# Winograd up-projection of both FFN layers: the per-pair body becomes a function, and the first weight set is finished before the FFN starts

A Trainium2 kernel in Tile, reviewed for correctness before it was run.

## The reference

~~~python
import jax, jax.numpy as jnp
from jax import lax
import numpy as np
D_MODEL = 1024
BATCH = 1
SEQ = 1024
DEPTH = 2
N_MIXERS = 2
N_MLA_LAYERS = (DEPTH + 1) // 2
N_GMLP_LAYERS = DEPTH // 2
MLA_HEADS = 8
QK_NOPE_DIM = 128
QK_ROPE_DIM = 64
V_HEAD_DIM = 128
Q_LORA_RANK = 384
KV_LORA_RANK = 256
ROPE_BASE = 10000.0
Q_BLOCK = 128
GMLP_CHUNK = 128
GMLP_HALF = 2 * D_MODEL
GMLP_GROUPS = 8
GMLP_GROUP_DIM = GMLP_HALF // GMLP_GROUPS
D_FF = 4 * D_MODEL
PLE_DIM = 256
NORM_EPS = 1e-6
MAX_POS_OFFSET = 4096
kernel_name = "hybrid_mla_chunked_gmlp_trunk"
def rms_norm(x, g):
    xf = x.astype(jnp.float32)
    y = xf * lax.rsqrt(jnp.mean(xf * xf, axis=-1, keepdims=True) + NORM_EPS)
    return (y * g.astype(jnp.float32)).astype(x.dtype)
def layer_norm(x, g, b):
    xf = x.astype(jnp.float32)
    mu = jnp.mean(xf, axis=-1, keepdims=True)
    xc = xf - mu
    y = xc * lax.rsqrt(jnp.mean(xc * xc, axis=-1, keepdims=True) + NORM_EPS)
    return (y * g.astype(jnp.float32) + b.astype(jnp.float32)).astype(x.dtype)
def rope_cos_sin(positions):
    inv_freq = ROPE_BASE ** (-(jnp.arange(0, QK_ROPE_DIM, 2, dtype=jnp.float32) / QK_ROPE_DIM))
    ang = positions.astype(jnp.float32)[..., None] * inv_freq
    return jnp.cos(ang), jnp.sin(ang)
def apply_rope(x, cos, sin):
    x1, x2 = jnp.split(x.astype(jnp.float32), 2, axis=-1)
    return jnp.concatenate([x1 * cos - x2 * sin, x2 * cos + x1 * sin], axis=-1).astype(x.dtype)
def mla_mixer(hn, cos, sin, w_down, q_lora_g, kv_lora_g, w_uq, w_ukv,
              q_nope_g, q_rope_g, k_nope_g, k_rope_g, w_out):
    B, S, _ = hn.shape
    H = MLA_HEADS
    lat = hn @ w_down
    c_q, c_kv, k_rope = jnp.split(lat, [Q_LORA_RANK, Q_LORA_RANK + KV_LORA_RANK], axis=-1)
    c_q = rms_norm(c_q, q_lora_g)
    c_kv = rms_norm(c_kv, kv_lora_g)
    q = (c_q @ w_uq).reshape(B, S, H, QK_NOPE_DIM + QK_ROPE_DIM)
    q_nope, q_rope = jnp.split(q, [QK_NOPE_DIM], axis=-1)
    kv = (c_kv @ w_ukv).reshape(B, S, H, QK_NOPE_DIM + V_HEAD_DIM)
    k_nope, v = jnp.split(kv, [QK_NOPE_DIM], axis=-1)
    q_nope = rms_norm(q_nope, q_nope_g)
    q_rope = apply_rope(rms_norm(q_rope, q_rope_g), cos[:, :, None], sin[:, :, None])
    k_nope = rms_norm(k_nope, k_nope_g)
    k_rope = apply_rope(rms_norm(k_rope, k_rope_g), cos, sin)
    scale = (QK_NOPE_DIM + QK_ROPE_DIM) ** -0.5
    outs = []
    for j in range(S // Q_BLOCK):
        q0 = j * Q_BLOCK
        kend = q0 + Q_BLOCK
        s = (jnp.einsum('bqhd,bkhd->bhqk', q_nope[:, q0:kend], k_nope[:, :kend])
             + jnp.einsum('bqhr,bkr->bhqk', q_rope[:, q0:kend], k_rope[:, :kend]))
        s = s.astype(jnp.float32) * scale
        causal = jnp.arange(kend)[None, :] <= (q0 + jnp.arange(Q_BLOCK))[:, None]
        s = jnp.where(causal, s, -jnp.inf)
        pr = jax.nn.softmax(s, axis=-1).astype(v.dtype)
        outs.append(jnp.einsum('bhqk,bkhd->bqhd', pr, v[:, :kend]))
    o = jnp.concatenate(outs, axis=1).reshape(B, S, H * V_HEAD_DIM)
    return o @ w_out
def gmlp_mixer(hn, w_in, ln_g, ln_b, w_s, b_s, w_out):
    B, S, _ = hn.shape
    z = jax.nn.gelu(hn @ w_in)
    u, v = jnp.split(z, 2, axis=-1)
    v = layer_norm(v, ln_g, ln_b)
    v = v.reshape(B, S // GMLP_CHUNK, GMLP_CHUNK, GMLP_GROUPS, GMLP_GROUP_DIM)
    mask = jnp.tril(jnp.ones((GMLP_CHUNK, GMLP_CHUNK), dtype=w_s.dtype))
    ws = w_s * mask
    sv = jnp.einsum('gts,bnsgd->bntgd', ws, v) + b_s.T[None, None, :, :, None]
    y = u * sv.reshape(B, S, GMLP_HALF)
    return y @ w_out
def setup_inputs(seed: int = 0) -> dict:
    key = jax.random.key(seed)
    ks = iter(jax.random.split(key, 40))
    def nrm(shape, scale):
        return jax.random.normal(next(ks), shape, dtype=jnp.float32) * scale
    def gain(shape):
        return 1.0 + nrm(shape, 0.02)
    nA, nB, D = N_MLA_LAYERS, N_GMLP_LAYERS, D_MODEL
    x = nrm((BATCH, SEQ, D), 1.0)
    p = nrm((DEPTH, BATCH, SEQ, PLE_DIM), 1.0)
    offs = jax.random.randint(next(ks), (BATCH, 1), 0, MAX_POS_OFFSET, dtype=jnp.int32)
    positions = offs + jnp.arange(SEQ, dtype=jnp.int32)[None, :]
    down_w = Q_LORA_RANK + KV_LORA_RANK + QK_ROPE_DIM
    return {
        "x": x,
        "p": p,
        "positions": positions,
        "norm_mix": gain((DEPTH, D)),
        "norm_ffn": gain((DEPTH, D)),
        "norm_ple": gain((DEPTH, D)),
        "mla_w_down": nrm((nA, D, down_w), D ** -0.5),
        "mla_q_lora_g": gain((nA, Q_LORA_RANK)),
        "mla_kv_lora_g": gain((nA, KV_LORA_RANK)),
        "mla_w_uq": nrm((nA, Q_LORA_RANK, MLA_HEADS * (QK_NOPE_DIM + QK_ROPE_DIM)), Q_LORA_RANK ** -0.5),
        "mla_w_ukv": nrm((nA, KV_LORA_RANK, MLA_HEADS * (QK_NOPE_DIM + V_HEAD_DIM)), KV_LORA_RANK ** -0.5),
        "mla_q_nope_g": gain((nA, QK_NOPE_DIM)),
        "mla_q_rope_g": gain((nA, QK_ROPE_DIM)),
        "mla_k_nope_g": gain((nA, QK_NOPE_DIM)),
        "mla_k_rope_g": gain((nA, QK_ROPE_DIM)),
        "mla_w_out": nrm((nA, MLA_HEADS * V_HEAD_DIM, D), 0.5 * (MLA_HEADS * V_HEAD_DIM) ** -0.5),
        "gmlp_w_in": nrm((nB, D, 2 * GMLP_HALF), D ** -0.5),
        "gmlp_ln_g": gain((nB, GMLP_HALF)),
        "gmlp_ln_b": nrm((nB, GMLP_HALF), 0.02),
        "gmlp_w_s": nrm((nB, GMLP_GROUPS, GMLP_CHUNK, GMLP_CHUNK), GMLP_CHUNK ** -0.5),
        "gmlp_b_s": 1.0 + nrm((nB, GMLP_GROUPS, GMLP_CHUNK), 0.1),
        "gmlp_w_out": nrm((nB, GMLP_HALF, D), 0.5 * GMLP_HALF ** -0.5),
        "ffn_w_up": nrm((DEPTH, D, D_FF), D ** -0.5),
        "ffn_w_down": nrm((DEPTH, D_FF, D), 0.5 * D_FF ** -0.5),
        "ple_w_gate": nrm((DEPTH, D, D), D ** -0.5),
        "ple_w_proj": nrm((DEPTH, PLE_DIM, D), PLE_DIM ** -0.5),
    }
def reference(x, p, positions, norm_mix, norm_ffn, norm_ple,
              mla_w_down, mla_q_lora_g, mla_kv_lora_g, mla_w_uq, mla_w_ukv,
              mla_q_nope_g, mla_q_rope_g, mla_k_nope_g, mla_k_rope_g, mla_w_out,
              gmlp_w_in, gmlp_ln_g, gmlp_ln_b, gmlp_w_s, gmlp_b_s, gmlp_w_out,
              ffn_w_up, ffn_w_down, ple_w_gate, ple_w_proj):
    cos, sin = rope_cos_sin(positions)
    h = x
    for i in range(DEPTH):
        hn = rms_norm(h, norm_mix[i])
        j = i // N_MIXERS
        if i % N_MIXERS == 0:
            mix = mla_mixer(hn, cos, sin, mla_w_down[j], mla_q_lora_g[j], mla_kv_lora_g[j],
                            mla_w_uq[j], mla_w_ukv[j], mla_q_nope_g[j], mla_q_rope_g[j],
                            mla_k_nope_g[j], mla_k_rope_g[j], mla_w_out[j])
        else:
            mix = gmlp_mixer(hn, gmlp_w_in[j], gmlp_ln_g[j], gmlp_ln_b[j],
                             gmlp_w_s[j], gmlp_b_s[j], gmlp_w_out[j])
        h = h + mix
        hn = rms_norm(h, norm_ffn[i])
        h = h + jnp.square(jax.nn.relu(hn @ ffn_w_up[i])) @ ffn_w_down[i]
        hn = rms_norm(h, norm_ple[i])
        h = h + jax.nn.sigmoid(hn @ ple_w_gate[i]) * (p[i] @ ple_w_proj[i])
    return h
_first_inputs = setup_inputs
def setup_inputs(seed=0):
    import zlib
    import numpy as np
    out = dict(_first_inputs(seed))
    spreads = {}
    factors = {'norm_mix': 8.0,
     'norm_ffn': 3.982,
     'norm_ple': 8.0,
     'mla_q_lora_g': 8.0,
     'mla_kv_lora_g': 8.0,
     'mla_q_nope_g': 8.0,
     'mla_q_rope_g': 8.0,
     'mla_k_nope_g': 8.0,
     'mla_k_rope_g': 8.0,
     'gmlp_ln_g': 8.0,
     'gmlp_ln_b': 8.0}
    for name, (base, spread) in spreads.items():
        noise = np.random.default_rng([zlib.crc32(name.encode()), seed]).standard_normal(out[name].shape)
        drawn = base * np.exp(spread * noise) if base else spread * noise
        out[name] = __import__('jax').numpy.asarray(drawn.astype(out[name].dtype))
    for name, factor in factors.items():
        out[name] = (out[name] * factor).astype(out[name].dtype)
    return out
_narrow_inputs = setup_inputs
def setup_inputs(seed=0):
    out = dict(_narrow_inputs(seed))
    wider = {'norm_ple': 12.0, 'gmlp_ln_g': 3.8, 'gmlp_ln_b': 3.84, 'gmlp_b_s': 4.32}
    for name, times in wider.items():
        mean = out[name].mean()
        out[name] = (mean + times * (out[name] - mean)).astype(out[name].dtype)
    return out
_drawn_inputs = setup_inputs
def setup_inputs(seed=0):
    import zlib
    import numpy as np
    out = dict(_drawn_inputs(seed))
    spreads = {}
    factors = {}
    for name, (base, spread) in spreads.items():
        noise = np.random.default_rng([zlib.crc32(name.encode()), seed]).standard_normal(out[name].shape)
        drawn = base * np.exp(spread * noise) if base else spread * noise
        out[name] = __import__('jax').numpy.asarray(drawn.astype(out[name].dtype))
    for name, factor in factors.items():
        out[name] = (out[name] * factor).astype(out[name].dtype)
    return out
~~~

## The kernel before

This version read memory that it had not written, or went out of bounds:

~~~text
RuntimeError: Attempt to read data for psum tensor f0u1g_6389 (id: 378) accessed memory that's potentially conflicting with
  - wo16_6103 (line 49, id: 371)
~~~

Parts that the change does not touch are left out, as marked.

~~~python
from contextlib import ExitStack
import concourse.bass as bass
import concourse.tile as tile
from concourse import mybir
from concourse.masks import make_identity
from concourse._compat import with_exitstack
F32 = mybir.dt.float32
F32R = mybir.dt.float32r
BF16 = mybir.dt.bfloat16
I32 = mybir.dt.int32
AF = mybir.ActivationFunctionType
ALU = mybir.AluOpType
AX = mybir.AxisListType
P = 128
T = 1024
D = 1024
KT = D // P
NB = T // P
H = 8
ND = 128
RD = 64
QL = 384
KL = 256
LAT = QL + KL + RD
FF = 4096
GH = 2048
EPS = 1e-6
SCALE = (ND + RD) ** -0.5
NEG = -1e30
QB, PB = 2, 2
LEAD = 304
LNEXP = "natural_log_exp_and_others"
HALF_PI = 1.5707963267948966
TWO_PI = 6.283185307179586
@with_exitstack
def trunk(ctx: ExitStack, tc: tile.TileContext, I, out):
    nc = tc.nc
    V, S, G, PE = nc.vector, nc.scalar, nc.gpsimd, nc.tensor
    const = ctx.enter_context(tc.tile_pool(name="const", bufs=1))
    pa = ctx.enter_context(tc.tile_pool(name="pa", bufs=2))
    ph = ctx.enter_context(tc.tile_pool(name="ph", bufs=8))
    pw = ctx.enter_context(tc.tile_pool(name="pw", bufs=8))
    pr = ctx.enter_context(tc.tile_pool(name="pr", bufs=3))
    pt = ctx.enter_context(tc.tile_pool(name="pt", bufs=4))
    pb = ctx.enter_context(tc.tile_pool(name="pb", bufs=1))
    ps = ctx.enter_context(tc.tile_pool(name="ps", bufs=2, space=bass.MemoryType.PSUM))
    pd = ctx.enter_context(tc.tile_pool(name="pd", bufs=1, space=bass.MemoryType.DRAM))
    def psg(name):
        return ps.tile([P, 1024], F32, tag="g", name=name, bufs=2)
    def pso(name):
        return ps.tile([P, 512], F32, tag="o", name=name, bufs=4)
    def tmp(name, shape=None, dt=F32):
        return pt.tile(shape or [P, 1024], dt, tag="t", name=name)
# ... lines 54 to 57 left out
    idf = const.tile([P, P], F32, name="idf")
    make_identity(nc, idf)
    onesr = const.tile([P, P], F32R, name="onesr")
    epst = const.tile([P, 1], F32, name="epst")
# ... lines 62 to 65 left out
    G.memset(const.tile([P, LEAD], F32, name="lead"), 0.0)
    NG = 3 * 2 * KT + 2
    gT = const.tile([P, NG], F32, name="gT")
    gqk = const.tile([P, 1], F32, name="gqk")
    def gains_in(pool, parts, name, eng):
        nr = sum(n for _, n in parts)
        raw = pool.tile([nr, P], F32, name=f"graw{name}")
# ... lines 73 to 77 left out
    def gains_turn(raw, nr, c0):
        gps = pso(f"gps{c0}")
        PE.transpose(gps[:, :nr], raw, idf[:nr, :nr])
        V.tensor_copy(gT[:, c0:c0 + nr], gps[:, :nr])
# ... lines 82 to 89 left out
    def load_block(w, k0, f0, nk=4, nf=256):
        cnt[0] += 1
        i = cnt[0]
        raw = pr.tile([P, nk, nf], F32, tag="raw", name=f"raw{i}")
        nc.sync.dma_start(raw, w[k0 * P:(k0 + nk) * P, f0:f0 + nf].rearrange("(k p) f -> p k f", p=P))
        hi = pw.tile([P, nk, nf], F32R, tag="w", name=f"wh{i}")
        lo = pw.tile([P, nk, nf], F32R, tag="w", name=f"wl{i}")
        split(hi, lo, raw)
        return hi, lo
    def load_packed(w, k0, f0, nk, nf):
        cnt[0] += 1
        i = cnt[0]
        raw = pr.tile([P, nk, nf], F32, tag="raw", name=f"raw{i}")
        nc.sync.dma_start(raw, w[k0 * P:(k0 + nk) * P, f0:f0 + nf].rearrange("(k p) f -> p k f", p=P))
        both = pw.tile([P, 2, nk, nf], F32R, tag="w", name=f"wb{i}")
# ... lines 105 to 107 left out
    CS = [slice(0, 512), slice(512, T)]
    def gemm(blocks, rhs, f, name, seq=False, only=None):
        if only is not None:
            acc = {only: pso(name)}
            units = [(acc[only], CS[only])]
            csets = [(only,)]
        else:
# ... lines 115 to 119 left out
            else:
                acc = [pso(f"{name}_{c}") for c in range(2)]
                units = [(acc[c], CS[c]) for c in range(2)]
            csets = [(0,), (1,)] if seq else [(0, 1)]
# ... lines 124 to 136 left out
    class Norm:
        def __init__(self, name, gains):
            self.name, self.g = name, gains
            self.hn = [[None, None] for _ in range(KT)]
            self.n = [0, 0]
            self.acc = self.rb = self.r = None
            self.shl, self.st = {}, {}
        def add(self, k, c, hk):
            self.add_split(k, c, hk)
            self.add_square(k, c, hk)
        def add_split(self, k, c, hk):
            n = f"{self.name}_{k}{c}"
            hi = phn.tile([P, 512], F32R, tag="hn", name=f"{n}h")
            lo = phn.tile([P, 512], F32R, tag="hn", name=f"{n}l")
            S.activation(hi, hk, AF.Copy, scale=self.g[k])
            V.scalar_tensor_tensor(lo, hk, self.g[k], f32(hi), op0=ALU.mult, op1=ALU.subtract)
            self.hn[k][c] = (hi, lo)
        def add_square(self, k, c, hk):
            n = f"{self.name}_{k}{c}"
            if self.acc is None:
                self.acc = pb.tile([P, T], F32, tag="acc", name=f"{self.name}_acc")
# ... lines 158 to 165 left out
        def halve(self, c):
            acc = self.acc[:, CS[c]]
            shl = tmp(f"{self.name}{c}_shl", [P, 2, 512], F32R)
            self.last = S.copy(shl[:, 0], acc)
            V.tensor_tensor(shl[:, 1], acc, f32(shl[:, 0]), op=ALU.subtract)
            self.shl[c] = shl
        def sums(self, c, st):
            if c not in self.shl:
                self.halve(c)
            shl = self.shl[c]
            mm(st, onesr, shl[:, 0], True, False)
            mm(st, onesr, shl[:, 1], False, True)
            self.st[c] = st
        def roots(self, *chunks):
            if self.rb is None:
                self.rb = pb.tile([P, T], F32, tag="rb", name=f"{self.name}_rb")
            with tc.issue_after(self.last.ins):
                table = S.preload_act_table_set(LNEXP)
            for c in chunks:
                rb, st = self.rb[:, CS[c]], self.st[c]
                with tc.issue_after(table.ins):
                    S.activation(rb, st, AF.Ln, bias=epst, scale=1.0 / D)
                vr = tmp(f"{self.name}{c}_vr", [P, 2, 512])
                v, rr = vr[:, 0], vr[:, 1]
                S.activation(v, st, AF.Identity, bias=epst, scale=1.0 / D)
                S.activation(rb, rb, AF.Exp, scale=-0.5)
                S.activation(rr, rb, AF.Square)
                V.scalar_tensor_tensor(v, v, -0.5, rr, op0=ALU.mult, op1=ALU.mult)
                V.scalar_tensor_tensor(rb, v, 1.5, rb, op0=ALU.add, op1=ALU.mult)
        def finish(self, c, st):
            self.sums(c, st)
            self.roots(c)
        def tokens(self, c, pp=None):
            if self.r is None:
                self.r = const.tile([P, NB], F32, tag="rtok", name=f"{self.name}_r")
            if pp is None:
                pp = pso(f"{self.name}_tok{c}")
            for b in range(4):
                PE.transpose(pp[:, b * P:(b + 1) * P], self.rb[:, (c * 4 + b) * P:(c * 4 + b + 1) * P], idf)
            V.tensor_copy(self.r[:, c * 4:c * 4 + 4], pp.rearrange("p (b q) -> p b q", q=P)[:, :, 0])
    class NormX(Norm):
        def __init__(self, name, gains, place, early):
# ... lines 208 to 211 left out
            self.hpark = pd.tile([KT, P, T], F32, name=f"{name}_hpark")
# ... lines 213 to 216 left out
        def add_pair(self, q, h):
            n = f"{self.name}_{q}"
            u = [tmp(f"{n}u{e}", [P, 2, 512]) for e in range(2)]
            for e in range(2):
                S.activation(u[e].rearrange("p c t -> p (c t)"), h[2 * q + e], AF.Copy, scale=self.g[2 * q + e])
            a = tmp(f"{n}a", [P, 2, 512])
            b = pw.tile([P, 2, 512], F32, tag="w", name=f"{n}b")
# ... lines 224 to 237 left out
            for e in range(2):
                k = 2 * q + e
                if self.acc is None:
                    self.acc = pb.tile([P, T], F32, tag="acc", name=f"{self.name}_acc")
# ... lines 242 to 253 left out
    def part(pool, tag, shape, name, idx):
        if name not in tiles:
            tiles[name] = pool.tile(shape, F32R, tag=tag, name=name)
        return tiles[name][:, idx]
    def single(name, c, q):
        return tuple(phn.tile([P, 512], F32R, tag="hn", name=f"{name}{c}{q}{x}") for x in "hl")
# ... lines 260 to 270 left out
    def wino_weights(w, f0):
# ... lines 272 to 274 left out
        for j in range(2):
            r = pr.tile([P, 4, 256], F32, tag="raw", name=f"{name}r{j}")
# ... lines 277 to 280 left out
        sa, sb = (ph.tile([P, 2, 4, 128], F32, tag="h", name=f"{name}s{x}") for x in "ab")
# ... lines 282 to 293 left out
        for what in ("A12", "A11", "S1", "S2", "S4", "S3", "A22"):
            wslot[0] = (wslot[0] + 1) % 12
            pool, tag = (ph, "h") if wslot[0] % 12 < 4 else (pw, "w")
            t = pool.tile([P, 2, 4, 128], F32R, tag=tag, name=f"{name}{what}")
# ... lines 298 to 306 left out
    PRODUCTS = [("B21", "y"), ("B11", "x"), ("T1", "z"), ("T2", "x"), ("B22", "z"), ("T3", "x"), ("T4", "x")]
    OPENS = {0, 1, 2}
    def product_x(o, t, xs, first, qs=range(4)):
        for q in qs:
            hi, lo = xs[q]
            wh, wl = t[:, 0, q], t[:, 1, q]
            st = first and q == 0
            for l, r, x, y in ((wh, hi, st, False), (wh, lo, False, False), (wl, hi, False, q == 3)):
                PE.matmul(o, l, r, start=x, stop=y, skip_group_check=not first)
    def wino_up(w, F, nrm, first, nm, out, side):
        gen, ready = first
        nfp = F // 256
        late = None
        for n in range(nfp):
            u = f"{nm}{n}"
            nxt = wino_weights(w, (n + 1) * 256) if n + 1 < nfp else None
            wt = list(ready)
            ready = []
            g = psg(f"{u}g")
            bank = {"x": g[:, CS[0]], "z": g[:, CS[1]], "y": pso(f"{u}y")}
            e0 = tmp(f"{u}e", [P, 2, 512])
            e1 = pe.tile([P, 512], F32, tag="e", name=f"{u}u2")
            row = [tmp(f"{u}a{x}", [P, 2, 512]) for x in range(2)]
            def weight(i):
                while len(wt) <= i:
                    wt.append(next(gen))
                return wt[i]
            def run(i, qs=range(4)):
                c, b = PRODUCTS[i]
                product_x(bank[b], weight(i), nrm.x[c], i in OPENS, qs)
            def prepare():
                if nxt is not None:
                    ready.append(next(nxt))
            def scale():
                if nrm.rb is None:
                    for c in range(2):
                        nrm.sums(c, pso(f"{u}st{c}"))
                    nrm.roots(0, 1)
                return nrm.rb
            if n == 0:
                for qs in (range(3), range(3, 4)):
                    for i in range(3):
                        run(i, qs)
                scale()
            else:
                run(0)
            S.copy(e0[:, 0], bank["y"])
            if late is not None:
                late()
            prepare()
            if n > 0:
                run(1)
            V.tensor_tensor(row[0][:, 0], bank["x"], e0[:, 0], op=ALU.add)
            prepare()
            if n > 0:
                run(2)
            S.copy(e0[:, 1], bank["z"])
            prepare()
            run(3)
            S.copy(e1, bank["x"])
            prepare()
            run(4)
            V.tensor_tensor(row[0][:, 1], bank["z"], e1, op=ALU.add)
            rb = scale()
            r0 = row[0].rearrange("p c t -> p (c t)")
            V.scalar_tensor_tensor(r0, r0, 0.0, rb, op0=ALU.max, op1=ALU.mult)
            S.activation(r0, r0, AF.Square)
            out(2 * n, r0)
            prepare()
            run(5)
            V.tensor_tensor(row[1][:, 1], bank["x"], e0[:, 1], op=ALU.add)
            V.scalar_tensor_tensor(row[1][:, 1], row[1][:, 1], 0.0, rb[:, CS[1]], op0=ALU.max, op1=ALU.mult)
            S.activation(row[1][:, 1], row[1][:, 1], AF.Square)
            prepare()
            side(n)
            def late(n=n, run=run, bank=bank, row=row, rb=rb, prepare=prepare):
                run(6)
                V.scalar_tensor_tensor(row[1][:, 0], bank["x"], 0.0, rb[:, CS[0]], op0=ALU.max, op1=ALU.mult)
                S.activation(row[1][:, 0], row[1][:, 0], AF.Square)
                out(2 * n + 1, row[1].rearrange("p c t -> p (c t)"))
            prepare()
            gen = nxt
        late()
    halves = {}
    NS = FF // 512
    def ffn(i, nrm, nxt, late, first, h=None):
        up, down = I["ffn_w_up"][i], I["ffn_w_down"][i]
        apark = pd.tile([FF // P, P, T], F32, name=f"f{i}_apark")
        def out(k, row):
            nc.sync.dma_start(apark[k], row)
        def slice_in(s):
            rhs = []
            if s % 2:
                ah, al = (pa.tile([P, 4, T], F32R, tag="a", name=f"f{i}_a{x}{s}") for x in "hl")
            for k in range(4):
                raw = pr.tile([P, T], F32, tag="raw", name=f"f{i}ar{s}{k}")
# ... lines 403 to 406 left out
                else:
                    row = []
                    for c in range(2):
                        hi, lo = (phn.tile([P, 512], F32R, tag="hn", name=f"f{i}a{s}{k}{c}{x}") for x in "hl")
                        split(hi, lo, raw[:, CS[c]])
                        row.append((hi, lo))
                    rhs.append(row)
                yield rhs
        gen = [slice_in(0)]
        rhs = []
        def side(n):
            if n == FF // 256 - 1:
                for _ in range(4):
                    rhs.append(next(gen[0]))
        wino_up(up, FF, nrm, first, f"f{i}u", out, side)
        cur = rhs[-1]
        h = [] if h is None else h
        for s in range(NS):
            if s == 1:
# ... lines 426 to 428 left out
            def step(j):
                if s == 0:
                    h.append(ph.tile([P, T], F32, tag="h", name=f"f{i}h{j}"))
                    nc.sync.dma_start(h[j], nrm.hpark[j])
                if more is not None and j % 2 == 1:
                    got.append(next(more))
            if s < NS - 1:
                down_slice(down, 4 * s, cur, h, f"f{i}d{s}", None, before=step)
                cur = got[-1]
            else:
                down_sweeps(down, 4 * s, cur, h, f"f{i}d{s}", nxt, late)
        return h
    def down_slice(w, k0, rhs, h, name, nxt, seq=False, before=None, after=None):
        for q in range(4):
            bl = [load_block(w, k0, q * 256)]
            for f in range(2):
                j = 2 * q + f
                if before is not None:
                    before(j)
                for u, c in gemm(bl, rhs, f, f"{name}{j}", seq and j == 0):
                    V.tensor_tensor(h[j][:, c], u, h[j][:, c], op=ALU.add)
                if nxt is not None and j % 2:
                    nxt.add_pair(j // 2, h)
                if after is not None:
                    after(j)
    def up_first(w):
        gen = wino_weights(w, 0)
        ready = []
        def after(j):
            if j >= 3:
                ready.append(next(gen))
        return gen, ready, after
    def down_sweeps(w, k0, rhs, h, name, nxt, late):
        for c in range(2):
            for j in range(KT):
                bl = [load_packed(w, k0, j * P, 4, P)]
                for u, cs in gemm(bl, rhs, 0, f"{name}{j}{c}", only=c):
                    V.tensor_tensor(h[j][:, cs], u, h[j][:, cs], op=ALU.add)
                nxt.add(j, c, h[j][:, CS[c]])
                if c == 1:
                    if j == 1:
                        nxt.halve(0)
                    if j == 3:
                        nxt.sums(0, pso(f"{name}st"))
                        nxt.roots(0)
                        late()
    def p_split(i):
        pth = pb.tile([P, 2, T], F32R, tag="pth", name=f"pth{i}")
        ptl = pb.tile([P, 2, T], F32R, tag="ptl", name=f"ptl{i}")
        for hf in range(2):
            raw = pr.tile([P, 4, 256], F32, tag="raw", name=f"praw{i}{hf}")
            nc.sync.dma_start(raw, I["p"][i, 0, hf * 512:(hf + 1) * 512, :].rearrange("(b p) f -> p b f", p=P))
            for k in range(2):
                pp = pso(f"pp{i}{hf}{k}")
                for b in range(4):
                    PE.transpose(pp[:, b * P:(b + 1) * P], raw[:, b, k * P:(k + 1) * P], idf)
                split(pth[:, k, CS[hf]], ptl[:, k, CS[hf]], pp)
        return pth, ptl
    def ple(i, h, nrm, nxt, pth, ptl):
        wg, wp = I["ple_w_gate"][i], I["ple_w_proj"][i]
        sig = [pa.tile([P, 4, T], F32, tag="a", name=f"sig{i}{j}") for j in range(2)]
        def gate(j, c):
            bl = [load_block(wg, 0, j * P, nk=8, nf=P)]
            for u, cs in gemm(bl, nrm.hn, 0, f"pg{i}{j}{c}", only=c):
                if j == 0 and c == 1:
                    nrm.finish(1, psg(f"pst{i}")[:, :512])
                sg = sig[j // 4][:, j % 4, cs]
                V.tensor_tensor(sg, u, nrm.rb[:, cs], op=ALU.mult)
                S.activation(sg, sg, AF.Sigmoid)
        wj = {}
        def proj(j, c):
            if c == 0:
                wj[j] = [load_packed(wp, 0, j * P, 2, P)]
            for u, cs in gemm(wj[j], rhs, 0, f"pj{i}{j}{c}", only=c):
# ... lines 503 to 505 left out
                if c == 0:
                    nxt.add_split(j, c, h[j][:, cs])
                nxt.add_square(j, c, h[j][:, cs])
        rhs = chunked(pth, ptl, 2)
        for j in range(KT):
# ... lines 511 to 517 left out
    def load_cols(w, f0, name, slots):
        nf = 256 if slots == "w" else 512
        if slots == "w":
            parts = [tuple(pw.tile([P, 4, 256], F32R, tag="w", name=f"{name}{x}{j}") for x in "hl") for j in range(2)]
            ks = [0, 4]
        elif slots == "a":
            dst = [pa.tile([P, 8, 512], F32R, tag="a", name=f"{name}{x}") for x in "hl"]
            parts = [(dst[0][:, 2 * j:2 * j + 2], dst[1][:, 2 * j:2 * j + 2]) for j in range(4)]
            ks = [0, 2, 4, 6]
        else:
            dst = [pb.tile([P, 4, 512], F32R, tag=f"pt{x}", name=f"{name}{x}") for x in "hl"]
            parts = [(dst[0][:, 2 * j:2 * j + 2], dst[1][:, 2 * j:2 * j + 2]) for j in range(2)]
            parts += [tuple(pw.tile([P, 2, 512], F32R, tag="w", name=f"{name}{x}{j}") for x in "hl") for j in range(2)]
            ks = [4, 6, 0, 2]
        for k0, (hi, lo) in zip(ks, parts):
            nk = hi.shape[1]
            raw = pr.tile([P, nk, nf], F32, tag="raw", name=f"{name}r{k0}")
# ... lines 535 to 537 left out
    def gmlp(h, nrm, nxt, after):
        w_in, w_out = I["gmlp_w_in"][0], I["gmlp_w_out"][0]
        vpark = pd.tile([NB, P, GH], F32, name="vpark")
        vst = tmp("vst", [P, NB, 5, 6])
        def proj_mm(o, w, b):
            c, bs = b // 4, slice((b % 4) * P, (b % 4 + 1) * P)
            for x, (k, wh, wl) in enumerate(w):
                rh, rl = nrm.hn[k][c]
                mm(o, rh[:, bs], wh, x == 0, False)
                mm(o, rh[:, bs], wl, False, False)
                mm(o, rl[:, bs], wh, False, x == KT - 1)
        def spatial_weights():
            wr = pr.tile([P, 8, P], F32, tag="raw", name="wsraw")
# ... lines 551 to 553 left out
            wsh = pb.tile([P, 8, P], F32R, tag="acc", name="wsh")
            wsl = pb.tile([P, 8, P], F32R, tag="rb", name="wsl")
            for hf in range(2):
                pp = pso(f"wsp{hf}")
                for g in range(4):
                    PE.transpose(pp[:, g * P:(g + 1) * P], wr[:, hf * 4 + g], idf)
# ... lines 560 to 562 left out
            nc.sync.dma_start(braw[:8, :P], I["gmlp_b_s"][0])
            bp = pso("bsp")
            PE.transpose(bp[:, :8], braw[:8, :P], idf[:8, :8])
            bst = const.tile([P, 8], F32, name="bst")
# ... lines 567 to 570 left out
        def stats(cc, b, o):
            _, f0, nf = plan[cc]
            t = tmp(f"vg{cc}{b}")[:, :nf]
            last = S.activation(t, o, AF.Gelu_apprx_tanh, scale=nrm.r[:, b:b + 1])
            V.bn_stats(vst[:, b, cc], t)
            G.dma_start(vpark[b, :, f0:f0 + nf], t)
            return last
        for cc, (_, f0, nf) in enumerate(plan):
            parts = load_cols(w_in, GH + plan[cc + 1][1], f"wv{cc + 1}", plan[cc + 1][0]) if cc < 4 else load_cols(w_in, 0, "wu0", "x")
            nw = []
            o = {}
            for b in range(NB):
                if cc > 0:
                    o[b] = pso(f"vp{cc}{b}")
                elif b % 2 == 0:
                    two = pso(f"vp{cc}{b}")
                    o[b], o[b + 1] = two[:, :nf], two[:, nf:]
                proj_mm(o[b][:, :nf], w, b)
                if cc == 0 and b == 2:
                    for j in range(KT):
                        nrm.add_split(j, 1, h[j][:, CS[1]])
                    nrm.sums(0, psg("gst0")[:, :512])
                if cc == 0 and b == 3:
                    nrm.sums(1, psg("gst1")[:, :512])
                    nrm.roots(0, 1)
                    tk = psg("gtok")
                    for c in range(2):
                        nrm.tokens(c, tk[:, CS[c]])
                if cc == 0 and (b < 3 or b % 2 == 0):
                    continue
                for x in sorted(o):
                    last = stats(cc, x, o.pop(x)[:, :nf])
                if b >= 2:
                    with tc.issue_after(last.ins):
                        for _ in range(2 if cc == 0 else 1):
                            nw += next(parts, [])
            w = nw
            if cc == 2:
                wsh, wsl, bst = spatial_weights()
        r = nrm.r
        mv = const.tile([P, NB, 2], F32, name="mv")
        for b in range(NB):
            V.bn_aggr(mv[:, b], vst[:, b])
        rs = rsqrt_small(mv[:, :, 1], EPS, "lnr")
        for gp in range(4):
# ... lines 616 to 621 left out
            yh, yl = (pa.tile([P, 4, T], F32R, tag="a", name=f"y{x}{gp}") for x in "hl")
            vhl = tmp(f"vhl{gp}", [P, 2, 512], F32R)
            us, vr = {}, {}
            def prep(b):
                if b % 2 == 0:
                    vr[0] = pr.tile([P, 2, 512], F32, tag="raw", name=f"vr{gp}{b}")
# ... lines 628 to 633 left out
            def unit(b):
                o = pso(f"up{gp}{b}")
                proj_mm(o, w, b)
                if b % 2 == 0:
                    us[b] = us[b + 1] = tmp(f"u{gp}{b}", [P, 2, 512])
                S.activation(us[b][:, b % 2], o, AF.Gelu_apprx_tanh, scale=r[:, b:b + 1])
            def spatial(b):
                u = us[b][:, b % 2]
                o = pso(f"sv{gp}{b}")
                for e in range(2):
                    g = 2 * gp + e
# ... lines 645 to 652 left out
            def turn_y(b):
                u = us.pop(b)[:, b % 2]
                pp = pso(f"yp{gp}{b}")
                for j in range(4):
                    PE.transpose(pp[:, j * P:(j + 1) * P], u[:, j * P:(j + 1) * P], idf)
# ... lines 658 to 670 left out
    def ple_out(i, h, nrm):
        wg, wp = I["ple_w_gate"][i], I["ple_w_proj"][i]
        def weights(q):
            f0 = q * 256
            both = tmp(f"ewp{q}", [P, 2, 2, 256], F32R)
            raw = pr.tile([P, 2, 256], F32, tag="raw", name=f"ewpr{q}")
# ... lines 677 to 679 left out
            if q % 2:
                t = pa.tile([P, 2, 8, 256], F32R, tag="a", name=f"ewg{q}")
                parts = [(t[:, 0, 4 * j:4 * j + 4], t[:, 1, 4 * j:4 * j + 4]) for j in range(2)]
            else:
                parts = [tuple(pw.tile([P, 4, 256], F32R, tag="w", name=f"ewg{q}{j}{x}") for x in "hl") for j in range(2)]
            gt = []
            for j, (hi, lo) in enumerate(parts):
                raw = pr.tile([P, 4, 256], F32, tag="raw", name=f"ewgr{q}{j}")
# ... lines 688 to 730 left out
    def mla(h, park):
        w_down, w_uq, w_ukv, w_out = (I[n][0] for n in ("mla_w_down", "mla_w_uq", "mla_w_ukv", "mla_w_out"))
        with tc.tile_pool(name="pm", bufs=1) as pm:
            g0 = gain(0, 0)
            idr = pm.tile([P, P], F32R, name="idr")
            V.tensor_copy(idr, idf)
            idb = pm.tile([P, P], BF16, name="idb")
# ... lines 738 to 742 left out
            maskb = pm.tile([P, P], BF16, name="maskb")
            V.tensor_copy(maskb, maskf[:, :P])
            def small_loads():
                pi = pm.tile([NB, P], I32, name="posi")
                G.dma_start(pi, I["positions"].rearrange("o (b p) -> (o b) p", p=P))
                gq = pm.tile([P, 2, RD], F32, name="gq")
                G.dma_start(gq[:, 0], I["mla_q_rope_g"].broadcast_to([P, RD]))
                G.dma_start(gq[:, 1], I["mla_k_rope_g"].broadcast_to([P, RD]))
                inv = pm.tile([P, 32], F32, name="inv")
# ... lines 752 to 758 left out
            def load_x(b):
                xraw[b] = pr.tile([P, D], F32, tag="raw", name=f"x{b}")
# ... lines 761 to 763 left out
            wraw = [pa.tile([P, 4, LAT], F32, tag="a", name=f"wdraw{j}") for j in range(2)]
# ... lines 765 to 769 left out
            def down_weight(k):
                if k < 4:
                    hi = ph.tile([P, LAT], F32R, tag="h", name=f"wdh{k}")
                    lo = ph.tile([P, LAT], F32R, tag="h", name=f"wdl{k}")
                elif k < 6:
                    hi = pm.tile([P, LAT], F32R, tag="pt", name=f"wdh{k}", bufs=4)
                    lo = pm.tile([P, LAT], F32R, tag="pt", name=f"wdl{k}", bufs=4)
                elif k < 7:
                    hi = pw.tile([P, LAT], F32R, tag="w", name=f"wdh{k}")
                    lo = pw.tile([P, LAT], F32R, tag="w", name=f"wdl{k}")
                else:
                    both = pm.tile([P, 2, LAT], F32R, tag="kt", name="wdk7")
# ... lines 782 to 790 left out
            glat = pb.tile([P, QL + KL], F32, tag="rb", name="glat")
# ... lines 792 to 794 left out
            c4 = [pa.tile([P, 4, T], F32R, tag="a", name=f"c4{x}") for x in "hl"]
            c1 = pb.tile([P, 2, T], F32R, tag="pth", name="c1")
            ct = [(c4[0][:, k], c4[1][:, k]) for k in range(4)] + [(c1[:, 0], c1[:, 1])]
            kr = pb.tile([P, NB, RD], F32, tag="acc", name="kr")
# ... lines 799 to 801 left out
            def block_x(b):
# ... lines 803 to 807 left out
                xh = pm.tile([P, KT, P], F32R, tag="q", name=f"xh{b}", bufs=QB)
                xl = pm.tile([P, KT, P], F32R, tag="p", name=f"xl{b}", bufs=PB)
# ... lines 810 to 821 left out
            def square_x(b, x, xh, xl):
                bs = slice(b * P, (b + 1) * P)
                ss0 = const.tile([P, 1], F32, tag="ss0", name=f"ss0{b}", bufs=3)
# ... lines 825 to 829 left out
            def block_lat(b):
                xh, xl = xhl.pop(b)
                lp = psg(f"lat{b}")
                A, B = lp[:, :QL], lp[:, 512:512 + KL + RD]
# ... lines 834 to 849 left out
                ss = const.tile([P, 4], F32, tag="ssl", name=f"ssl{b}", bufs=2)
# ... lines 851 to 853 left out
                v0 = const.tile([P, 1], F32, tag="v0", name=f"v0{b}", bufs=2)
# ... lines 855 to 881 left out
            krt = pb.tile([P, T], F32R, tag="rb", name="krt")
# ... lines 883 to 901 left out
            qb = pm.tile([P, NB, ND + RD], F32, tag="qb", name="qb")
# ... lines 903 to 906 left out
            def q_weights(hp, part):
                n = 384
                nk = 2 - part
                raw = pr.tile([P, nk, n], F32, tag="raw", name=f"qw{hp}{part}")
                nc.sync.dma_start(raw, w_uq[part * 256:part * 256 + nk * P, hp * n:(hp + 1) * n].rearrange("(k p) f -> p k f", p=P))
                if part == 0:
                    hi, lo = (pw.tile([P, 2, n], F32R, tag="w", name=f"qw{x}{hp}") for x in "hl")
# ... lines 914 to 916 left out
                else:
                    both = pw.tile([P, 2, n], F32R, tag="w", name=f"qw2{hp}")
                    head_split(both[:, 0], both[:, 1], raw[:, 0])
                    wq[hp].append((both[:, 0], both[:, 1]))
            def kv_weights(hd):
                raw = pr.tile([P, 2, 256], F32, tag="raw", name=f"kvw{hd}")
                nc.sync.dma_start(raw, w_ukv[:, hd * 256:(hd + 1) * 256].rearrange("(k p) f -> p k f", p=P))
                both = pw.tile([P, 2, 2, 256], F32R, tag="w", name=f"kvb{hd}")
# ... lines 925 to 932 left out
            def project(hd, p):
                if p == 0:
                    kT[hd] = pm.tile([P, 2, T], F32R, tag="kt", name=f"kT{hd}")
                u = f"{hd}{p}"
                bss = [slice((2 * p + i) * P, (2 * p + i + 1) * P) for i in range(2)]
                pk = pso(f"pk{u}")
                kv = pk.rearrange("p (i d) -> p i d", i=2)
                for i in range(2):
# ... lines 941 to 946 left out
                vv = pm.tile([P, 2, 256], F32R, tag="v", name=f"v{u}", bufs=8)
# ... lines 948 to 952 left out
                if hd % 2 == 0:
                    for i in range(2):
                        pq = pso(f"pq{u}{i}")[:, :384]
                        product(pq, bss[i], wq[hd // 2], 0)
                        S.copy(qa[:, i], pq[:, :192])
# ... lines 958 to 962 left out
                ss = const.tile([P, 6], F32, tag="ssq", name=f"ssq{u}", bufs=3)
                junk = t[:, 896:]
                for i in range(2):
                    S.activation(junk, kn[:, i], AF.Square, scale=ND ** -0.5, accum_out=ss[:, i:i + 1])
                for i in range(2):
                    S.activation(junk, q0[:, i, :ND], AF.Square, scale=ND ** -0.5, accum_out=ss[:, 2 + i:3 + i])
                    S.activation(junk[:, :RD], q0[:, i, ND:], AF.Square, scale=0.125, accum_out=ss[:, 4 + i:5 + i])
                r = rsqrt_small(ss, EPS, f"rq{u}")
                V.tensor_tensor(kn, kn, r[:, 0:2].unsqueeze(2).broadcast_to([P, 2, ND]), op=ALU.mult)
# ... lines 972 to 982 left out
            tab = pb.tile([P, 4, NB, RD], F32, tag="ptl", name="tab")
# ... lines 984 to 991 left out
            pf = pm.tile([NB, P], F32, name="posf")
            V.tensor_copy(pf, pi)
            pp = pso("posp")
            PE.transpose(pp[:, :NB], pf, idf[:NB, :NB])
            pos = const.tile([P, NB], F32, name="pos")
# ... lines 997 to 1016 left out
            def turn(hd, p):
                u = f"{hd}{p}"
                kn, qn, dup = proj.pop((hd, p))
                tk, tq = pso(f"tk{u}"), pso(f"tq{u}")
                for i in range(2):
                    PE.transpose(tk[:, i * P:(i + 1) * P], kn[:, i], idf)
# ... lines 1023 to 1027 left out
                kh, kl = kT[hd][:, 0, ksl], kT[hd][:, 1, ksl]
                S.activation(kh, tk[:, :256], AF.Copy, scale=gqk)
                V.scalar_tensor_tensor(kl, tk[:, :256], gqk, f32(kh), op0=ALU.mult, op1=ALU.subtract)
                q = pm.tile([P, 2, 2, 256], F32R, tag="q", name=f"q{u}", bufs=QB)
# ... lines 1032 to 1035 left out
            def prob_tile(name):
                np_[0] += 1
                if np_[0] % 3 == 0:
                    return pb.tile([P, T], F32, tag="acc", name=name)
                return pm.tile([P, T], F32, tag="p", name=name, bufs=PB)
            def scores(hd, p, rows):
                q = qt[hd, p]
                kh, kl = kT[hd][:, 0], kT[hd][:, 1]
                for i in rows:
# ... lines 1045 to 1049 left out
                    sp = psg(f"s{u}")
                    qs = slice(i * P, (i + 1) * P)
                    for c in range(ns):
                        o = sp[:, c * 512:c * 512 + w]
                        ks = slice(c * w, (c + 1) * w)
                        mm(o, q[:, 0, 0, qs], kh[:, ks], True, False)
                        mm(o, q[:, 0, 0, qs], kl[:, ks], False, False)
                        mm(o, q[:, 1, 0, qs], kh[:, ks], False, False)
                        if c == ns - 1:
                            mm(sp[:, c * 512 + w - P:c * 512 + w], idb, maskb, False, False)
                        mm(o, q[:, 0, 1, qs], krt[:, ks], False, False)
                        mm(o, q[:, 1, 1, qs], krt[:, ks], False, True)
                    sv = sp.rearrange("p (c x) -> p c x", c=2)[:, :ns, :w]
                    sm = const.tile([P, 4], F32, tag="sm", name=f"sm{u}", bufs=4)
# ... lines 1064 to 1070 left out
            def turn_p(hd, p, groups):
                pp = [prob[hd, 2 * p + i] for i in range(2)]
                res = pts.setdefault((hd, p), [])
                for g in groups:
                    if g > p:
                        break
                    tp = pso(f"pt{hd}{p}{g}")
                    n = 384 if g == p else 512
                    for i in range(2):
# ... lines 1080 to 1085 left out
                    pt_ = pm.tile([P, 2, 512], F32R, tag="pt", name=f"pt{hd}{p}{g}", bufs=4)
# ... lines 1087 to 1089 left out
            def values(hd, p):
                ptx = pts.pop((hd, p))
                av = pso(f"av{hd}{p}")
                seq = []
                for kb in list(range(2 * p)) + [2 * p, 2 * p + 1]:
                    v = vt[hd, kb // 2]
                    s0 = (kb % 2) * P
# ... lines 1097 to 1106 left out
                if p == 0:
                    O[hd] = ph.tile([P, T], F32, tag="h", name=f"O{hd}")
# ... lines 1109 to 1112 left out
            for x in range(1, nu + 3):
# ... lines 1114 to 1135 left out
                if x == nu:
                    oh, ol = (pa.tile([P, 4, T], F32R, tag="a", name=f"o4{x}") for x in "hl")
# ... lines 1138 to 1141 left out
                    for k in range(KT):
                        t = ph.tile([P, T], F32, tag="h", name=f"h{k}")
# ... lines 1144 to 1149 left out
    def rope_tables(tab, pos, gq, inv):
        MAGIC = 12582912.0
# ... lines 1152 to 1161 left out
        hp = const.tile([P, 1], F32, name="hp")
        G.memset(hp, HALF_PI)
        S.activation(c, a, AF.Abs)
        with tc.issue_after(S.activation(b, a, AF.Sin, scale=0.5).ins):
            last = S.activation(c, c, AF.Sin, scale=-0.5, bias=hp)
        V.tensor_tensor(a, b, b, op=ALU.mult)
        V.tensor_scalar(a, a, -2.0, 1.0, op0=ALU.mult, op1=ALU.add)
# ... lines 1169 to 1171 left out
        for e in range(2):
# ... lines 1173 to 1177 left out
            V.tensor_tensor(tab[:, 2 * e + 1, :, 32:], sin, lo, op=ALU.mult)
        return last
    def rsqrt_small(ss, eps, name):
        n = ss.shape[1]
        v, r, t = (const.tile([P, 8], F32, tag=f"rs{x}", name=f"{name}{x}", bufs=3)[:, :n] for x in "vrt")
        V.tensor_scalar(v, ss, eps, None, op0=ALU.add)
        S.activation(r, v, AF.Ln)
        S.activation(r, r, AF.Exp, scale=-0.5)
        V.tensor_tensor(t, r, r, op=ALU.mult)
        V.scalar_tensor_tensor(t, v, -0.5, t, op0=ALU.mult, op1=ALU.mult)
        V.scalar_tensor_tensor(r, t, 1.5, r, op0=ALU.add, op1=ALU.mult)
        return r
    park = pd.tile([KT, P, T], F32, name="park")
# ... lines 1191 to 1202 left out
    phn = ctx.enter_context(tc.tile_pool(name="phn", bufs=32))
    pe = ctx.enter_context(tc.tile_pool(name="pe", bufs=1))
    n1 = NormX("n1", gain(1, 0), place0, ("T2", "B22"))
    rhs1 = []
    for k in range(4, 8):
        pair = []
        for c in range(2):
            oh = phn.tile([P, 512], F32R, tag="hn", name=f"oh{k}{c}")
            ol = phn.tile([P, 512], F32R, tag="hn", name=f"ol{k}{c}")
            split(oh, ol, O[k][:, CS[c]])
            pair.append((oh, ol))
        rhs1.append(pair)
    gen, ready, after = up_first(I["ffn_w_up"][0])
    down_slice(I["mla_w_out"][0], 4, rhs1, h, "wo1", n1, after=after)
    n1.rest()
    n2 = Norm("n2", gain(2, 0))
    h = ffn(0, n1, n2, lambda: None, (gen, ready))
    n3 = Norm("n3", gain(0, 1))
    ple(0, h, n2, n3, *halves[0])
    n4 = NormX("n4", gain(1, 1), place1, ())
    gen, ready, after = up_first(I["ffn_w_up"][1])
    gmlp(h, n3, n4, after)
    n4.rest()
    n5 = Norm("n5", gain(2, 1))
    hf = []
    last = ple_out(1, hf, n5)
    ffn(1, n4, n5, lambda: next(last), (gen, ready), hf)
    next(last, None)
_INS = ["x", "p", "positions", "norm_mix", "norm_ffn", "norm_ple", "mla_w_down", "mla_q_lora_g", "mla_kv_lora_g",
        "mla_w_uq", "mla_w_ukv", "mla_q_nope_g", "mla_q_rope_g", "mla_k_nope_g", "mla_k_rope_g", "mla_w_out",
        "gmlp_w_in", "gmlp_ln_g", "gmlp_ln_b", "gmlp_w_s", "gmlp_b_s", "gmlp_w_out", "ffn_w_up", "ffn_w_down",
        "ple_w_gate", "ple_w_proj"]
_OUTS = [((1, 1024, 1024), "float32")]
def kernel(**inputs):
# ... lines 1237 to 1243 left out
    for name in _INS:
        a = _np.ascontiguousarray(inputs[name])
        arrays[f"in_{name}_dram"] = a
        args[name] = nc.dram_tensor(f"in_{name}_dram", a.shape, _mybir.dt.from_np(a.dtype), kind="ExternalInput").ap()
    outs = []
    for i, (shape, dtype) in enumerate(_OUTS):
        dt = _mybir.dt.from_np(_np.dtype(dtype))
        outs.append(nc.dram_tensor(f"out_{i}_dram", shape, dt, kind="ExternalOutput").ap())
# ... lines 1252 to 1256 left out
~~~

## The change

Each pair of 128-row output blocks in `wino_up` leaves its seventh product to be issued during the next pair, so that TensorE has work while the next pair's first bank is copied out. The body of the loop moves into `pair(n, gen, wt, late)`, so that the deferred `last()` keeps the banks, weights and rows of the pair that made it. `ready += list(gen)` builds the remaining weights of pair 0 before each FFN, so that all seven exist in order when the deferred product wants the last one.

~~~diff
--- before.py
+++ after.py
@@ -313,42 +313,37 @@
             st = first and q == 0
             for l, r, x, y in ((wh, hi, st, False), (wh, lo, False, False), (wl, hi, False, q == 3)):
                 PE.matmul(o, l, r, start=x, stop=y, skip_group_check=not first)
     def wino_up(w, F, nrm, first, nm, out, side):
-        gen, ready = first
         nfp = F // 256
-        late = None
-        for n in range(nfp):
+        def scale(u):
+            if nrm.rb is None:
+                for c in range(2):
+                    nrm.sums(c, pso(f"{u}st{c}"))
+                nrm.roots(0, 1)
+            return nrm.rb
+        def pair(n, gen, wt, late):
             u = f"{nm}{n}"
             nxt = wino_weights(w, (n + 1) * 256) if n + 1 < nfp else None
-            wt = list(ready)
             ready = []
             g = psg(f"{u}g")
             bank = {"x": g[:, CS[0]], "z": g[:, CS[1]], "y": pso(f"{u}y")}
             e0 = tmp(f"{u}e", [P, 2, 512])
             e1 = pe.tile([P, 512], F32, tag="e", name=f"{u}u2")
             row = [tmp(f"{u}a{x}", [P, 2, 512]) for x in range(2)]
-            def weight(i):
+            def run(i, qs=range(4)):
                 while len(wt) <= i:
                     wt.append(next(gen))
-                return wt[i]
-            def run(i, qs=range(4)):
                 c, b = PRODUCTS[i]
-                product_x(bank[b], weight(i), nrm.x[c], i in OPENS, qs)
+                product_x(bank[b], wt[i], nrm.x[c], i in OPENS, qs)
             def prepare():
                 if nxt is not None:
                     ready.append(next(nxt))
-            def scale():
-                if nrm.rb is None:
-                    for c in range(2):
-                        nrm.sums(c, pso(f"{u}st{c}"))
-                    nrm.roots(0, 1)
-                return nrm.rb
             if n == 0:
                 for qs in (range(3), range(3, 4)):
                     for i in range(3):
                         run(i, qs)
-                scale()
+                scale(u)
             else:
                 run(0)
             S.copy(e0[:, 0], bank["y"])
             if late is not None:
@@ -366,9 +361,9 @@
             S.copy(e1, bank["x"])
             prepare()
             run(4)
             V.tensor_tensor(row[0][:, 1], bank["z"], e1, op=ALU.add)
-            rb = scale()
+            rb = nrm.rb
             r0 = row[0].rearrange("p c t -> p (c t)")
             V.scalar_tensor_tensor(r0, r0, 0.0, rb, op0=ALU.max, op1=ALU.mult)
             S.activation(r0, r0, AF.Square)
             out(2 * n, r0)
@@ -378,15 +373,19 @@
             V.scalar_tensor_tensor(row[1][:, 1], row[1][:, 1], 0.0, rb[:, CS[1]], op0=ALU.max, op1=ALU.mult)
             S.activation(row[1][:, 1], row[1][:, 1], AF.Square)
             prepare()
             side(n)
-            def late(n=n, run=run, bank=bank, row=row, rb=rb, prepare=prepare):
+            prepare()
+            def last():
                 run(6)
                 V.scalar_tensor_tensor(row[1][:, 0], bank["x"], 0.0, rb[:, CS[0]], op0=ALU.max, op1=ALU.mult)
                 S.activation(row[1][:, 0], row[1][:, 0], AF.Square)
                 out(2 * n + 1, row[1].rearrange("p c t -> p (c t)"))
-            prepare()
-            gen = nxt
+            return nxt, ready, last
+        gen, ready = first
+        late = None
+        for n in range(nfp):
+            gen, ready, late = pair(n, gen, ready, late)
         late()
     halves = {}
     NS = FF // 512
     def ffn(i, nrm, nxt, late, first, h=None):
@@ -1214,16 +1213,18 @@
         rhs1.append(pair)
     gen, ready, after = up_first(I["ffn_w_up"][0])
     down_slice(I["mla_w_out"][0], 4, rhs1, h, "wo1", n1, after=after)
     n1.rest()
+    ready += list(gen)
     n2 = Norm("n2", gain(2, 0))
     h = ffn(0, n1, n2, lambda: None, (gen, ready))
     n3 = Norm("n3", gain(0, 1))
     ple(0, h, n2, n3, *halves[0])
     n4 = NormX("n4", gain(1, 1), place1, ())
     gen, ready, after = up_first(I["ffn_w_up"][1])
     gmlp(h, n3, n4, after)
     n4.rest()
+    ready += list(gen)
     n5 = Norm("n5", gain(2, 1))
     hf = []
     last = ple_out(1, hf, n5)
     ffn(1, n4, n5, lambda: next(last), (gen, ready), hf)
~~~

## The check

The check is the build for the chip, then a run in the instruction-level simulator with its race detector on. The run must end, and the outputs must be finite and agree with the reference within bounds. The ways it can end:

A. it passes
B. a data race: two accesses to the same memory (SBUF, PSUM or DRAM) that nothing orders, a PSUM bank conflict among them
C. a semaphore race: a wait that different increments can meet, or an increment or clear that is not ordered with a wait and can change what the wait sees
D. deadlock or hang: instructions wait on each other for ever, whether the build finds the cycle, the simulator stops, or the run times out
E. NaN or inf turns up in an output or on the way
F. wrong values: finite, but they differ from the reference by more than the check allows
G. a read of memory that was never written or still holds another tile's data, or an access out of bounds
H. the build refuses the kernel: no space, an operand or instruction that the hardware rules do not allow, or a check of the builder such as low-precision accumulation
I. the chip stops the program with an error

## The review, before the run

**Cause of the earlier failure.** The old `late` bound `run` by default argument. `run` itself looked up `bank` and `weight` in the scope of `wino_up`, which the next trip had already rebound. Trip 1's `run(6)` therefore issued a matmul with start=False into the new `f0u1g`, whose bytes still belonged to `wo16`. That matches the message. In the new code `bank`, `wt`, `gen`, `row` and `rb` are locals of one call of `pair`, and `last` closes over that call. The late product goes to its own `bank["x"]`.

**First writes of the banks.** For n>0, x opens at product 1, z at product 2 and y at product 0. All three are in `OPENS`, so start=True at q=0, and each has a whole 2 KiB bank. Products 3, 5 and 6 accumulate on x and product 4 on z after the opening. For n=0 the q=3 pass comes second and does not restart a group. Safe.

**PSUM slots.** Tag g has 2 slots. The new g is first written at `run(1)`, after `late()`, so g of n-1 and g of n are the only two live. Tag o has 4 slots. Trip 0 holds y and two `st` tiles; later trips hold one y. Safe.

**Weight counts.** `after` pulls for j=3..7, which gives five, and `list(gen)` adds S3 and A22, which makes seven. Each `pair` calls `prepare()` seven times: after late, row 0 left, z copy, x copy, `out(2 * n`, the square of row 1, and after `side`. No generator is pulled an eighth time, and `wt[6]` exists when `last` runs. Without the added line, pair 0's A22 would be made only inside pair 1, after pair 1's seven.

**Weight slots.** The peak is eight live weights: w6 of one pair and w0..w6 of the next, which are consecutive in the rotation of 12. At most 8 fall in `pw` (8 slots) and 4 in `ph`. Two generations of `sa`/`sb` add 4 to `ph`, for 8 of 8. Before an FFN, at most seven weights are held.

The rotation moves by one for FFN 1, because 112 weights are now made in FFN 0 instead of 111. The same bound holds at any offset.

**Raw slots.** By the Winograd block layout, pair 0's raw tiles now probably live until A22 is built, after `rest()`. `pr` has three slots, so `load_block` keeps at least one while both raw tiles are held. Those loads retire without needing A22, so there is no cycle.

**Temporaries.** Tag t has 4 slots. Across the boundary `row[1]` of n, the new `e0` and the new `row[0]` are live. `row[1]` leaves by DMA inside `late()`, before the new `row[1]` is first written. `e1` ends before the next pair writes it. Safe.

**Algebra.** y=P2; x goes P1, U2, U3, then the C21 term; z goes P5, then P5+P3. Row 0 is P1+P2 and U2+P5+P3. Row 1 is U3+P5 on the right and x after product 6 on the left, if T4 carries the minus sign (built in lines not shown). `rb[:, CS[0]]` goes with the left half and `CS[1]` with the right. `nrm.rb` is set by `scale(u)` in trip 0 before `rb = nrm.rb`.

**Parked rows.** `side(15)` reads `apark[0..3]`, written in pairs 0 and 1. Row 31 is written by the final `late()`, before slice 7 is requested. The DRAM tile is tracked. `slice_in(0)` takes 16 `hn` slots while at most T4's tiles are still needed, so it fits in 32.

**Scope.** `ready +=` extends the list that `up_first` returned, and the parameter `late` shadows the outer name without reassigning it. An exhausted `gen` is never asked again.

**Least trust.** The parts that the failed run never reached deserve the least: pairs 1 to 15, the down slices, gMLP and FFN 1. `NormX.rest`, `place1` and the tail of `wino_weights` are not shown. A slot cycle around `n4.rest()`, or a wrong T4 sign, could hide there. Nothing visible points to either.

Chances: A 0.71, B 0.02, C 0.01, D 0.07, E 0.02, F 0.07, G 0.06, H 0.03, I 0.01.

Forecast: A

## The result

The version passed the check. It also gave the right result on a Trainium2 chip.

## Why

**What the earlier run pins down.** The tool named `f0u1g`, the `g` tile of trip 1 in FFN 0, read while its bytes still belonged to `wo16`. In the old loop `late` fixed `run=run` as a default, but the body of `run` used `bank` and `weight` as free names of `wino_up`. Trip 1 had rebound both before `late()` was called. `run(6)` is not in `OPENS`, so it issued start=False, an accumulation into a tile whose opening product, `run(1)`, was still to come.

**What orders it now.** `bank`, `wt`, `gen`, `row` and `rb` are locals of one call of `pair`, and `last` closes over that call. The caller only carries values: `gen, ready, late = pair(n, gen, ready, late)`. Product 6 therefore lands in the x bank that products 1, 3 and 5 of the same pair filled, and the row goes to `out(2 * n + 1, ...)` with that pair's `n`.

**Two g tiles live at once.** The new `g` is first written at `run(1)`, after `late()` has run, so the two slots of tag `g` hold pair n-1 and pair n only. Three open pairs with their `g` tiles live at once would need a third slot (not run).

**The accumulation.** x is opened once, by product 1 at q=0, and closed at each q=3. The later products add after a stop. The Trainium skill, page "PSUM — Partial Sum Buffer", says that the stop flag has no observable effect on the chip, and that a start clears only its own bank and quadrants. x and z are the two halves of a 1024-column fp32 tile, one bank each. y is its own tile.

**The weights.** `after` pulls five for j = 3 to 7, and `ready += list(gen)` adds S3 and A22. Every later pair gets seven from the seven `prepare()` calls of the pair before it. Thus `wt[6]` is that pair's A22 when `last` runs.

A half repair would have been worse than the first fault. With the right bank but the old `weight`, `wt[6]` would have been the next pair's A22, because trip 0 had already prepared all seven. The memory checks would see nothing, and every deferred half row except the last pair's would be finite and wrong (not run).

**The scale.** `rb = nrm.rb` is safe because trip 0 calls `scale(u)` before it, and later pairs use the same `Norm` object.

**What is not settled.** The closure and `ready += list(gen)` came in one change, and no run has one without the other. With the closure alone, pair 0's `gen` parameter would still yield the right A22, only later, after pair 1's seven. Whether the slots would bear that is open. The pass shows that both FFNs, `n1.rest()` and `n4.rest()` complete with the added pulls, but it gives no error margins.

## On a chip

A simulator pass leaves open whether the chip really adds products 3, 5 and 6 after an earlier stop flag, with other groups started in between; the PSUM page's measurements of the has_written bits say it does. Here a run on a Trainium2 chip also gave the right result, which closes this for that run only.

## The review in hindsight

The forecast was right. The deciding step was to read the tool message against Python's scoping: "`run` itself looked up `bank` and `weight` in the scope of `wino_up`, which the next trip had already rebound", and then to check that the per-pair state that `last` uses is local to `pair`. Counting five plus two weights before the FFN and seven `prepare()` calls in each pair closed the other half.

One statement is loose. "`side(15)` reads `apark[0..3]`, written in pairs 0 and 1" overlooks the deferral: rows 1 and 3 are stored by `last()`, which is called in pairs 1 and 2. Both come well before pair 15, so the conclusion stands. The review also says when A22 would be built without the added line, but not whether that would fail; no run tells.

## What to carry to other kernels

When work from one trip is deferred into the next, list every free name of the deferred function and of each function it calls. Binding the inner function as a default does not freeze the names that function looks up. Check the weight and the output row along with the destination tile: a rebound tile can draw a memory error, while a rebound weight may give nothing but wrong numbers. A function called once per trip, with its state as locals, keeps the next trip from rebinding those names; the slots of the tiles that the deferral keeps live still need their own count.
